# A change to a kernel

A Trainium2 kernel in raw Bass for eight cores. Each change is traced through the code before it is run; then its result is given, and at the end why.

## The inputs

From the reference program:

~~~python
D_MODEL = 1024
BATCH = 1
SEQ = 1024
DEPTH = 1
HY_WIDTH = 768
HY_ORDER = 2
HY_SHORT_CONV = 3
HY_EMB_DIM = 33
HY_FILTER_HIDDEN = 64
HY_FAST_DECAY = 0.3
HY_SLOW_DECAY = 1.5
HY_DECAY_TARGET = 1e-2
HY_MOD_SHIFT = 0.0
HEAD_DIM = 64
HEADS_PER_GROUP = 8
DILATED_GROUPS = ((128, 1), (512, 4), (2048, 16))
N_GROUPS = 3
AT_HEADS = N_GROUPS * HEADS_PER_GROUP
AT_QKV = AT_HEADS * HEAD_DIM
AT_WIDTH = HEADS_PER_GROUP * HEAD_DIM
BAND_BLOCK = 64
NORM_EPS = 1e-6
NEG_INF = -1e30
IN_COLS = 3 * HY_WIDTH + HY_WIDTH + 3 * AT_QKV + AT_WIDTH + 2 * D_MODEL
kernel_name = 'hybrid_hyena_dilated_attn_encoder_block'
_drawn_inputs = setup_inputs
def setup_inputs(seed: int = 0) -> dict:
    key = jax.random.key(seed)
    ks = jax.random.split(key, 20)
    f32 = jnp.float32
    def nrm(k, shape, scale):
        return jax.random.normal(k, shape, f32) * scale
    return {
        'x': nrm(ks[0], (BATCH, SEQ, D_MODEL), 1.0),
        'norm_g': 1.0 + nrm(ks[1], (DEPTH, D_MODEL), 0.05),
        'w_in': nrm(ks[2], (DEPTH, D_MODEL, IN_COLS), D_MODEL ** -0.5),
        'b_in': nrm(ks[3], (DEPTH, IN_COLS), 0.02),
        'conv_w': nrm(ks[4], (DEPTH, HY_SHORT_CONV, 3 * HY_WIDTH), HY_SHORT_CONV ** -0.5),
        'conv_b': nrm(ks[5], (DEPTH, 3 * HY_WIDTH), 0.02),
        'hf_w1': nrm(ks[6], (DEPTH, HY_EMB_DIM, HY_FILTER_HIDDEN), HY_EMB_DIM ** -0.5),
        'hf_b1': nrm(ks[7], (DEPTH, HY_FILTER_HIDDEN), 0.02),
        'hf_w2': nrm(ks[8], (DEPTH, HY_FILTER_HIDDEN, HY_FILTER_HIDDEN), HY_FILTER_HIDDEN ** -0.5),
        'hf_b2': nrm(ks[9], (DEPTH, HY_FILTER_HIDDEN), 0.02),
        'hf_w3': nrm(ks[10], (DEPTH, HY_FILTER_HIDDEN, HY_FILTER_HIDDEN), HY_FILTER_HIDDEN ** -0.5),
        'hf_b3': nrm(ks[11], (DEPTH, HY_FILTER_HIDDEN), 0.02),
        'hf_w4': nrm(ks[12], (DEPTH, HY_FILTER_HIDDEN, HY_ORDER * 2 * HY_WIDTH), 0.02),
        'hf_freq': 1.0 + nrm(ks[13], (DEPTH, HY_FILTER_HIDDEN), 0.05),
        'hy_skip': nrm(ks[14], (DEPTH, HY_ORDER, HY_WIDTH), 0.1),
        'q_norm_g': 1.0 + nrm(ks[15], (DEPTH, HEAD_DIM), 0.05),
        'k_norm_g': 1.0 + nrm(ks[16], (DEPTH, HEAD_DIM), 0.05),
        'w_hy_out': nrm(ks[17], (DEPTH, HY_WIDTH, D_MODEL), HY_WIDTH ** -0.5),
        'w_at_out': nrm(ks[18], (DEPTH, AT_WIDTH, D_MODEL), AT_WIDTH ** -0.5),
        'w_out': nrm(ks[19], (DEPTH, D_MODEL, D_MODEL), D_MODEL ** -0.5),
    }
def setup_inputs(seed=0):
    import zlib
    import numpy as np
    out = dict(_drawn_inputs(seed))
    spreads = {}
    factors = {'hf_b1': 4.566,
     'hf_b2': 4.061,
     'hf_b3': 3.887,
     'q_norm_g': 8.0,
     'k_norm_g': 8.0,
     'hf_freq': 2.681}
    for name, (base, spread) in spreads.items():
        noise = np.random.default_rng([zlib.crc32(name.encode()), seed]).standard_normal(out[name].shape)
        drawn = base * np.exp(spread * noise) if base else spread * noise
        out[name] = jnp.asarray(drawn.astype(out[name].dtype))
    for name, factor in factors.items():
        out[name] = (out[name] * factor).astype(out[name].dtype)
    return out
~~~

## The kernel

This version passes the check below. Parts that the changes do not touch are left out, as marked.

~~~python
from contextlib import ExitStack
import concourse.bass as bass
from concourse import mybir
F32 = mybir.dt.float32
F32R = mybir.dt.float32r
ACT = mybir.ActivationFunctionType
ALU = mybir.AluOpType
CORES = 8
P = 128
D = 1024
S = 1024
KT = D // P
HY = 768
HYT = HY // P
# ... lines 15 to 20 stand in the diff
COL_QKV = 4 * HY
# ... lines 22 to 25 left out
OWN_STEP = 4
# ... lines 27 to 33 left out
N_KEYS = 1024
NAT_A = 768
NAT_B = S - NAT_A
NJ, NM = 8, 16
CH = 128
CHUNKS = HY // CH
class Arena:
    def __init__(self, nc, start, end):
        self.nc, self.at, self.end = nc, start, end
    def take(self, name, shape, dt=F32):
        n = 4
        for d in shape[1:]:
            n *= d
        t = self.nc.alloc_sbuf_tensor_at(name, shape, dt, offset=self.at)
        self.at += (n + 31) // 32 * 32
        assert self.at <= self.end, (name, self.at, self.end)
        return t
def sems(ctx, nc, *names):
    return [ctx.enter_context(nc.semaphore(n)) for n in names]
class Panels:
    ELEMS = 2048
    def __init__(self, ctx, nc, name, arena, sources, raw, more=None):
        self.sources = sources
        self.raw = [arena.take(f"{name}_raw{b}", [P, self.ELEMS]) for b in range(raw)]
        if more:
            self.raw.append(more.take(f"{name}_raw{raw}", [P, self.ELEMS]))
        self.n_raw = len(self.raw)
        self.split = [arena.take(f"{name}_split{b}", [P, 2, self.ELEMS], F32R) for b in range(2)]
        self.name, self.wide_from = name, len(sources)
        self.loaded = sems(ctx, nc, *[f"{name}_loaded{b}" for b in range(self.n_raw)])
        self.high_done, self.low_done = sems(ctx, nc, f"{name}_high", f"{name}_low")
# ... lines 65 to 76 left out
    def high(self, act, u, free=None):
# ... lines 78 to 87 left out
def columns(w, first, width, k0=0, k1=None):
# ... lines 89 to 91 left out
def normalise(nc, ps, keep, arena, io):
# ... lines 93 to 95 left out
    NT, RING = len(tiles), 6
# ... lines 97 to 102 left out
        x_in = sems(ctx, nc, *[f"x_in{t}" for t in range(RING)])
        gain_in, table_in, scale_in, rows_clear, rows_ready, cols_full, cols_kept, gains_ready = sems(
            ctx, nc, "gain_in", "table_in", "scale_in", "rows_clear", "rows_ready", "cols_full", "cols_kept", "gains_ready")
        squared, mean_done, root_done, rstd_done, scaled, turned, x_high, x_low = sems(
            ctx, nc, "squared", "mean_done", "root_done", "rstd_done", "x_scaled", "x_turned", "x_high", "x_low")
        bank = lambda t: ps[:, 2 * (t % 3):2 * (t % 3) + 2, :].rearrange("p a (k n) -> p (a k) n", n=P)
# ... lines 109 to 218 left out
    xa, xb, xe, panels = keep["xa"], keep["xb"], keep["xe"], keep["panels"]
# ... lines 220 to 223 left out
    gate = arena.take("hy_gate", [P, 2, P])
# ... lines 225 to 233 left out
        proj_done, bank_free, z_clear, z_ready, conv_step, conv_done, turned, tok_ready, gate_ready, mul_done = sems(
            ctx, nc, "proj_done", "bank_free", "z_clear", "z_ready", "conv_step", "conv_done", "turned", "tok_ready",
            "gate_ready", "mul_done")
# ... lines 237 to 409 left out
def in_panels(w):
    out = [columns(w, first, 256) for first in range(0, 4 * HY, 256)]
    out += [columns(w, first_column(kind, g) + 256 * h, 256) for kind in "kq" for g in range(GROUPS) for h in range(2)]
    for kind, n in ROW_JOBS:
# ... lines 414 to 420 stand in the diff
    sqr = later.take("qk_squares", [P, 2, WINDOW])
    root = later.take("qk_root", [P, 2, WINDOW])
# ... lines 423 to 448 left out
    with ExitStack() as ctx:
# ... lines 450 to 464 left out
        with nc.Block() as block:
            @block.sync
# ... lines 467 to 472 stand in the diff
                for job, (kind, n) in enumerate(ROW_JOBS):
# ... lines 474 to 476 left out
                    pool.dma_start(bias[:], io["b_in"][0][first:first + 512].partition_broadcast(P)).then_inc(bias_in, 16)
# ... lines 478 to 560 left out
            def _(dve):
# ... lines 562 to 577 left out
                for job, (kind, n) in enumerate(ROW_JOBS):
# ... lines 579 to 582 left out
                    for i in range(first_row[job], first_row[job + 1]):
                        dst = val[:, i, :] if kind == "v" else gate_of(n)
                        dve.wait_ge(row_full, i + 1)
                        dve.tensor_tensor(dst, ps[:, i % 8, :], bias[:], ALU.add).then_inc(row_kept, 1)
EVEN, ODD = (0, 2, 4, 6), (1, 3, 5, 7)
# ... lines 588 to 594 stand in the diff
        self.spectra = low.take("spectra", [P, 3, 4, 2, 2 * CH])
        at_scores = low.at - 8 * N_KEYS
# ... lines 597 to 641 stand in the diff
    step("turn", 0)
    step("taps", 0, 1)
# ... lines 644 to 655 left out
    step("score", 4)
    step("taps", 1, 0)
# ... lines 658 to 704 stand in the diff
    def of(n, name, *args):
        if 0 <= n < CHUNKS:
# ... lines 707 to 746 left out
def step_counts():
    order, nth, seen = {}, {}, {}
# ... lines 749 to 752 left out
    def latest(step, name, *args):
        same = lambda s: s[0] == name and all(a is None or a == b for a, b in zip(args, s[1:]))
        return max([nth[s] for s in order if same(s) and order[s] < order[step]], default=0)
# ... lines 756 to 758 left out
def attend_and_mix(nc, ps, keep, high, mix, panels):
    k_t, q_t, val, at_gate, ident, stat = keep["k_t"], keep["q_t"], keep["val"], keep["at_gate"], keep["sq"][:, 0, :], keep["stat"]
    o_high, o_low = keep["o_parts"]
    sc, og, p_t, p_short, dist = mix.scores, mix.out_gated, mix.p_t, mix.p_short, mix.dist
    h_t, x2g = keep["h_t"], keep["x2g"]
# ... lines 764 to 779 stand in the diff
# ... lines 780 to 782 left out
    flat = lambda ap: ap.rearrange("p a c -> p (a c)") if len(ap.shape) == 3 else ap.rearrange("p a b c -> p (a b c)")
# ... lines 784 to 787 left out
    kept = lambda c: slice(0, 2) if c % 2 == 0 else slice(0, 3, 2)
    nth, latest = step_counts()
    y_count = lambda i: 2 * i + (i + 3) // 4
    with ExitStack() as ctx:
        zero_full, zero_ready, taps_full, row_cleared, taps_ready, folded_ready, f_full, f_kept, k_full, k_kept = sems(
            ctx, nc, "zero_full", "zero_ready", "taps_full", "row_cleared", "taps_ready", "folded_ready", "f_full", "f_kept", "k_full",
            "k_kept")
        sc_full, sc_ready, neg_ready, exp_done, pt_full, pt_kept, pv_done, rden_ready, o_ready, ot_full, ot_high, ot_low = sems(
# ... lines 796 to 802 stand in the diff
        own_full, own_kept, own_done, y_ready, y_high_done, y_low_done = sems(
            ctx, nc, "own_full", "own_kept", "own_done", "y_ready", "y_high_done", "y_low_done")
        def regroup_class(eng, c, o, n, classes):
# ... lines 806 to 816 stand in the diff
                eng.wait_ge(r_full, 2 * c)
            for j in range(NJ):
                if j in classes:
                    eng.dma_start(flat(back[:, j:j + 1]), mid_t[class_rows(j)].rearrange("q m c -> q (m c)")).then_inc(back_in[j], 16)
        def regroup_filter(eng, c, n, j):
            eng.wait_ge(f_kept, 4 * c + n + 1)
            if n == 0 and c:
                eng.wait_ge(k_full, 8 * c)
            eng.dma_start(filt[class_rows(j)].rearrange("q m o c -> q (m o c)"), flat(stage_f[:, j])).then_inc(sent_f[j], 16)
# ... lines 826 to 846 stand in the diff
                    if s == 1:
                        regroup_time(sync, c, EVEN)
# ... lines 849 to 860 stand in the diff
                def taps(c, n):
                    at = 4 * c + n
                    pool.wait_ge(taps_ready, at + 1)
# ... lines 864 to 878 left out
            def _(pe):
                def score(e):
                    rows, pair = slice(64 * (e % 2), 64 * (e % 2) + 64), e // 2
                    if e:
                        pe.wait_ge(sc_ready, e)
                    for g, (first, width) in enumerate(KEYS):
                        for a in range(first, first + width, 512) if g == 0 else (first,):
                            b = min(first + width, (a // 512 + 1) * 512)
                            last = pe.matmul(ps[:, 2 + a // 512, a % 512:a % 512 + b - a], q_t[rows, pair, g, :],
                                             k_t[rows, pair, a:b], start=True, stop=True)
                    last.then_inc(sc_full, 1)
# ... lines 890 to 898 left out
                def weigh(e):
# ... lines 900 to 905 left out
                    last.then_inc(pv_done, 1)
                def out():
                    pe.wait_ge(o_ready, 2)
                    for j in range(PAIRS):
# ... lines 910 to 928 stand in the diff
                        pe.wait_ge(taps_ready, latest(step, "taps"))
                        pe.wait_ge(d_kept, latest(step, "first", None, 0, 0))
# ... lines 931 to 935 left out
                def filter(c, n):
# ... lines 937 to 951 left out
                def spectrum(c, g):
# ... lines 953 to 955 left out
                    step = ("spectrum", c, g)
                    if c == 0:
                        pe.wait_ge(taps_ready, latest(step, "taps"))
                        pe.wait_ge(f_kept, latest(step, "filter"))
                    else:
                        pe.wait_ge(d_kept, latest(step, "first", None, 0, 1))
                    if g >= 2:
# ... lines 963 to 968 left out
                def first(c, o, n):
                    step = ("first", c, o, n)
                    if o:
# ... lines 972 to 978 stand in the diff
                    elif o == 0:
                        pe.wait_ge(f_kept, latest(step, "filter"))
                        pe.wait_ge(k_kept, latest(step, "spectrum"))
# ... lines 982 to 987 left out
                    last.then_inc(d_full, 1)
                def second(c, o, g):
# ... lines 990 to 996 stand in the diff
                        pe.wait_ge(prod_done, at - 2)
                    for r in range(2):
                        for side in range(2):
                            out = ps[half(side), 4 + g % 2, r * 2 * CH:(r + 1) * 2 * CH]
                            if g or side:
                                last = pe.matmul(out, m2(2 if side else 1, r), mids[o][:, 4 * g + side:4 * g + side + 3:2, :], start=True, stop=True)
                            else:
                                pe.matmul(out[:, 0:CH], m2(0, r), mids[o][:, 0, :], start=True, stop=True)
                                last = pe.matmul(out[:, CH:2 * CH], m2(1, r), mids[o][:, 2, :], start=True, stop=True)
                    last.then_inc(x_full, 1)
# ... lines 1007 to 1026 left out
                def last_product(c, n):
# ... lines 1028 to 1031 left out
                    if n == 0:
                        pe.wait_ge(i_kept, latest(step, "inverse"))
                    else:
                        pe.wait_ge(prod_done, latest(step, "second"))
                        pe.wait_ge(y_ready, latest(step, "own_last"))
                    for j in range(4 * n, 4 * n + 4):
                        pe.wait_ge(back_in[j], 16 * (c + 1))
                    for j0 in (4 * n, 4 * n + 2):
                        for h in range(2):
                            for j in (j0, j0 + 1):
                                for t in range(2):
# ... lines 1043 to 1045 left out
                def own(c):
# ... lines 1047 to 1071 left out
            def _(act):
                def score(e):
                    act.wait_ge(neg_ready, e + 1)
                    act.activation(sc[:, e % 2, :], sc[:, e % 2, :], ACT.Exp, bias=stat[:, 1, e:e + 1], scale=HEAD_SLOPE ** (e + 1),
                                   accum_out=stat[:, 2, e:e + 1]).then_inc(exp_done, 1)
# ... lines 1077 to 1082 left out
                def out():
                    act.wait_ge(ot_full, 1)
                    act.activation(o_high[:].rearrange("p a n -> p (a n)"), ps[:, 7, :], ACT.Copy).then_inc(ot_high, 1)
                def filter(c, n):
# ... lines 1087 to 1091 left out
                    act.activation(stage_f[:, 2 * n:2 * n + 2].rearrange("p j h o c -> p h j (o c)"),
# ... lines 1093 to 1100 stand in the diff
                        act.wait_ge(ot_full, 1)
                    act.activation(spectra[:, kept(c), g // 2, :, (g % 2) * CH:(g % 2 + 1) * CH].rearrange("p o r c -> p r o c"),
                                   ps[:, spectrum_bank(c, g), :].rearrange("p (r o c) -> p r o c", r=2, o=2), ACT.Copy).then_inc(k_kept, 1)
# ... lines 1104 to 1113 stand in the diff
                    if s == 0 and c:
                        for j in range(NJ):
                            act.wait_ge(back_in[j], 16 * c)
                    act.activation(mid_t[:, 8 * s:8 * s + 8].rearrange("p (m h) c -> p h m c", h=2),
                                   ps[:, 6:8, :].rearrange("p h (m c) -> p h m c", m=4), ACT.Copy).then_inc(i_kept, 1)
                def own(c):
                    act.wait_ge(own_full, c + 1)
                    if c:
                        act.wait_ge(own_done, c)
                    act.activation(own_rows[:].rearrange("p (h a) n -> p h (a n)", h=2), ps[:, 6:8, 0:2 * CH], ACT.Copy).then_inc(own_kept, 1)
                def own_last(c):
# ... lines 1125 to 1128 left out
                do = dict(score=score, turn=turn, out=out, filter=filter, spectrum=spectrum, first=first, inverse=inverse, own=own, own_last=own_last)
                all_steps(lambda name, *a: do[name](*a) if name in do else None)
            @block.vector
            def _(dve):
                def score(e):
                    if e == 0:
                        dve.wait_ge(mix.dist_in, 16)
                    dve.wait_ge(sc_full, e + 1)
                    if e >= 2:
                        dve.wait_ge(pt_full, e - 1)
                    dve.tensor_tensor_reduce(sc[:, e % 2, :], ps[:, 2:4, :].rearrange("p a n -> p (a n)"), dist[:], 1.0, -3e38, ALU.add, ALU.max,
                                             stat[:, 0, e:e + 1]).then_inc(sc_ready, 1)
                    dve.wait_ge(sc_ready, e + 1)
                    dve.tensor_scalar(stat[:, 1, e:e + 1], stat[:, 0, e:e + 1], -HEAD_SLOPE ** (e + 1), None, ALU.mult).then_inc(neg_ready, 1)
                def turn(e):
                    dve.wait_ge(pt_full, e + 1)
# ... lines 1145 to 1151 stand in the diff
                    dve.wait_ge(pv_done, HEADS)
                    dve.tensor_tensor(og[:].rearrange("p (e d) -> p e d", d=HD), ps[:, 7, :].rearrange("p (e d) -> p e d", d=HD),
# ... lines 1154 to 1172 stand in the diff
                    t = tapped[:, n % 2]
                    op = dve.tensor_tensor(t.rearrange("p d j o c -> p (d j) o c"), ps[:, 0:2, :].rearrange("p d (j o c) -> p (d j) o c", j=2, o=2),
                                           dec[:, n].unsqueeze(2).to_broadcast([P, 4, 2, CH]), ALU.mult)
                    if n:
                        op.then_inc(taps_ready, 1)
                    else:
# ... lines 1179 to 1186 stand in the diff
                    dve.wait_ge(x_full, at)
                    if g == 0:
                        dve.wait_ge(k_kept, 8 * c + 8)
                    if at > 2:
                        dve.wait_ge(y_done, y_count(at - 2))
                    prod = prods[:, at % 2]
                    dve.tensor_tensor(prod.rearrange("p (x k) n -> p x k n", x=2),
                                      ps[:, 4 + g % 2, :].rearrange("p (x n) -> p x n", x=2).unsqueeze(2).to_broadcast([P, 2, 2, 2 * CH]),
                                      spec.unsqueeze(1).to_broadcast([P, 2, 2, 2 * CH]), ALU.mult).then_inc(prod_done, 1)
                    dve.wait_ge(prod_done, at)
                    if o == 0:
                        dve.wait_ge(own_full, latest(("second", c, o, g), "own"))
                    else:
                        dve.wait_ge(i_full, latest(("second", c, o, g), "inverse", None, g // 2))
                    dve.tensor_tensor(ybuf[:, g, 0], prod[:, 0], prod[:, 3], ALU.subtract).then_inc(y_done, 1)
                    dve.tensor_tensor(ybuf[:, g, 1], prod[:, 1], prod[:, 2], ALU.add).then_inc(y_done, 1)
                    if g == 0:
                        dve.wait_ge(y_done, y_count(at) - 1)
                        dve.tensor_copy(ybuf[0:1, 0, :, 0:CH], prod[0:1, 0:4:3, 0:CH]).then_inc(y_done, 1)
# ... lines 1206 to 1215 left out
                def own_last(c):
# ... lines 1217 to 1220 left out
                    dve.wait_ge(y_high_done, c + 1)
# ... lines 1222 to 1228 stand in the diff
    return [columns(w, 0, D, k, k + 2) for w in (w_at, w_hy, w_out) for k in range(0, w.shape[0] // P, 2)]
def merge(nc, ps, keep, panels, arena, io, out):
    ident, mix = keep["sq"][:, 0, :], keep["mix"]
    m_high, m_low = [arena.take(f"merged_{n}", [P, KT, P], F32R) for n in ("high", "low")]
    parts = {"at": keep["o_parts"], "hy": keep["y_parts"], "out": (m_high, m_low)}
    merged = arena.take("merged", [P, D])
    branch = arena.take("branch", [P, D])
    x_own = arena.take("x_own", [P, D])
    N_U = len(panels.sources)
    jobs = [("at", 0, PAIRS // 2), ("hy", PAIRS // 2, HYT // 2), ("out", PAIRS // 2 + HYT // 2, KT // 2)]
    with ExitStack() as ctx:
        x_in, product_done, panel_used, at_gated, hy_gated, merged_ready, turned, m_high_done, m_low_done, o_ready, stored = sems(
            ctx, nc, "x_own_in", "up_done", "up_panel_used", "at_gated", "hy_gated", "merged_ready", "m_turned", "m_high_done",
            "m_low_done", "o_ready", "stored")
        with nc.Block() as block:
            @block.sync
            def _(sync):
                for u in range(EARLY, N_U):
                    panels.load(sync, u)
                sync.dma_start(x_own[:], io["x_ext"][OWN:OWN + P, :]).then_inc(x_in, 16)
                sync.wait_ge(o_ready, 1)
# ... lines 1250 to 1280 left out
            def _(dve):
# ... lines 1282 to 1301 left out
                dve.tensor_tensor(x_own[:], bank(2), x_own[:], ALU.add).then_inc(o_ready, 1)
def program(nc, io, out):
    v_tok = nc.dram_tensor("v_tok_d", (CHUNKS, P, NJ * CH), F32).ap()
    x1_tok = nc.dram_tensor("x1_tok_d", (CHUNKS, P, NJ * CH), F32).ap()
    end = nc.sbuf_usable_end
    end_in = (end - 4 * Panels.ELEMS) // 64 * 64
    with ExitStack() as ctx:
        ps = ctx.enter_context(nc.psum_tensor("psum", [P, 8, 512], F32))
        base = (nc.sbuf_base + 63) // 64 * 64
        kept = Arena(nc, base, end)
        keep = {"sq": kept.take("squares_sb", [P, 2, P]), "cols_in": kept.take("cols_in", [P, NB_IN]),
                "cols_p": kept.take("cols_p", [P, ROWS_P]), "eps": kept.take("eps_sb", [P, 1]),
                "q_gain": kept.take("q_gain", [P, PAIRS]), "stat": kept.take("softmax_stat", [P, 4, HEADS]),
                "x2g": kept.take("x2_gated", [P, HYT, P]), "h_t": kept.take("h_t", [P, S])}
        written_later = kept.at
# ... lines 1317 to 1323 left out
        after = main.at
        keep["xb"] = [main.take(f"xb_{n}", [P, KT, NAT_B], F32R) for n in ("high", "low")]
        normalise(nc, ps, keep, Arena(nc, main.at, end_in), io)
        hyena_in(nc, ps, keep, Arena(nc, main.at, end_in), io, v_tok, x1_tok)
# ... lines 1328 to 1340 stand in the diff
        assert EARLY * panels.ELEMS == 2 * NM * CH + NJ * 2 * 2 * CH and panels.n_raw == 2 * EARLY
        attend_and_mix(nc, ps, keep, Arena(nc, after_gates, end), mix, panels)
        merge(nc, ps, keep, panels, last, io, out)
def transform_tables():
    import math
    import numpy as np
    f32 = np.float32
# ... lines 1348 to 1352 left out
    def inverse(k1, c, n):
# ... lines 1354 to 1406 left out
        cols = np.concatenate([np.nonzero(jj == j)[0] for j in (r, r + 4)])
# ... lines 1408 to 1421 left out
    decay = np.exp(-(t[:, None] * deltas[None, :]).astype(f32).astype(np.float64))
    order_back = (length - order) % length
    z_t = np.concatenate([z[order].T, z[order_back].T], 1)
    decay[0] = 0.0
    decay = np.stack([decay[o].reshape(4, 2, 128, 6, 128) for o in (order, order_back)]).transpose(4, 3, 1, 0, 2, 5).reshape(6, 128, 2048)
# ... lines 1427 to 1438 left out
    dist = np.concatenate([near, 4 * np.abs(i - k1), 4 * np.abs(i - k2)], 1)
# ... lines 1440 to 1454 left out
    w4 = given["hf_w4"][0].reshape(HD, 2, 2, HY)
    common["w4_zero"] = w4[:, :, 0].reshape(HD, 2 * HY)
    maps = []
    for core in range(CORES):
        back, r = divmod(core, OWN_STEP)
        x = given["x"][0][::-1] if back else given["x"][0]
        own = OWN_STEP * np.arange(S // OWN_STEP) + r
# ... lines 1462 to 1470 left out
    io = {k[3:]: nc.dram_tensor(k, a.shape, _mybir.dt.from_np(a.dtype), kind="ExternalInput").ap() for k, a in maps[0].items()}
# ... lines 1472 to 1475 left out
    for core in range(CORES):
        back, r = divmod(core, OWN_STEP)
        own = OWN_STEP * np.arange(P) + r
        y[0, S - 1 - own if back else own] = results[core]["out_rows"]
    return y
~~~

## The check

Each version is built for the chip and then run in the instruction-level simulator with its race detector on. The run must end, and the outputs must be finite and agree with the reference within bounds. A version can fail by a data race, a semaphore race, a deadlock, NaN or inf, wrong values, a read of memory that it has not written, or a refusal by the build. The simulator fills memory that was never written with NaN and refuses most reads of bytes that still belong to an earlier tile.

## Change 1, to the kernel above

~~~diff
--- before.py
+++ after.py
@@ -15,6 +15,7 @@
 HD = 64
 HEADS = 8
 HEAD_SLOPE = 0.5
+ZERO_PARTS = 3
 PAIRS = 4
 GROUPS = 3
 COL_GATE_HY = 3 * HY
@@ -414,7 +415,7 @@
         first = first_column("v", n) if kind == "v" else COL_GATE_AT + 512 * n
         out += [columns(w, first, 512, k0, k0 + 4) for k0 in (0, 4)]
     return out
-def own_inputs(nc, ps, keep, arena, later, io):
+def own_inputs(nc, ps, keep, arena, later, io, mix):
     xa, xe, panels, sq, cols_in, cols_p = keep["xa"], keep["xe"], keep["panels"], keep["sq"], keep["cols_in"], keep["cols_p"]
     k_t, q_t, val = keep["k_t"], keep["q_t"], keep["val"]
     bias = arena.take("row_bias", [P, 512])
@@ -467,6 +468,7 @@
             def _(sync):
                 for u in range(U_QK + panels.n_raw, UNTIL):
                     panels.load(sync, u)
+                mix.load_early(sync, panels)
             @block.gpsimd
             def _(pool):
                 pool.memset(eps[:], EPS).then_inc(eps_ready, 1)
@@ -588,7 +590,7 @@
 def class_rows(j):
     return slice(4 * (j % 2) + j // 2, P, NJ)
 class MixInputs:
-    def __init__(self, ctx, nc, low, io, v_tok, x1_tok):
+    def __init__(self, ctx, nc, low, early, io, v_tok, x1_tok):
         self.io, self.v_tok, self.x1_tok = io, v_tok, x1_tok
         self.filt = low.take("filter_mid", [P, NM, 2, CH])
         self.stage_f = low.take("stage_filter", [P, NJ, 2, 2, CH])
@@ -597,45 +599,57 @@
         self.folded = low.take("filter_folded", [P, 4, 2, 2, CH])
         self.dec = low.take("decay_chunk", [P, 4, 4, CH])
         self.tapped = low.take("filter_taps", [P, 2, 2, 2, 2, CH])
-        at_mid = low.at
-        self.mid_a = low.take("data_mid_a", [P, NM, CH])
+        at_w4 = low.at
+        self.w4 = low.take("w4_all", [P, 2, HY])
+        self.x1 = low.take("x1_chunk", [P, NJ, CH])
         self.v = low.take("v_chunk", [P, NJ, CH])
-        at_x1 = low.at
-        self.x1 = low.take("x1_chunk", [P, NJ, CH])
         self.dft = low.take("dft_sb", [P, 23, P])
         self.inv_own1 = low.take("inv_own1", [P, 4, 32])
         self.inv_own2 = low.take("inv_own2", [P, 4, P])
-        self.w4 = low.take("w4_all", [P, 2, HY])
+        self.mid_a = low.take("data_mid_a", [P, NM, CH])
         at_y = low.at
         self.ybuf = low.take("y_spectrum", [P, 4, 2, 2 * CH])
-        over = Arena(nc, at_y, low.at)
-        self.w4z = over.take("w4_zero", [HD + 1, 2 * HY])
-        self.p_short = over.take("probs_t_short", [P, 2, 2, P])
+        at_own = low.at
+        self.own_rows = low.take("own_rows", [P, 4, P])
+        self.zero = low.take("zero_taps", [P, 2, 2 * CH])
+        assert at_w4 == early[0]
+        self.w4z = Arena(nc, early[1], early[1] + 4 * Panels.ELEMS).take("w4_zero", [HD + 1, 2 * HY])
+        self.dist = Arena(nc, early[2], early[2] + 4 * Panels.ELEMS).take("distances", [P, N_KEYS])
+        self.p_short = Arena(nc, at_own, low.at).take("probs_t_short", [P, 2, 2, P])
         self.scores = Arena(nc, at_scores, at_scores + 8 * N_KEYS).take("scores", [P, 2, N_KEYS])
         self.out_gated = Arena(nc, at_scores, at_scores + 8 * N_KEYS).take("out_gated", [P, 512])
-        self.p_t = Arena(nc, at_mid, low.at).take("probs_t", [P, 2, NJ, P])
-        self.dist = Arena(nc, at_x1, low.at).take("distances", [P, N_KEYS])
-        self.dft_in, self.w4_in, self.dec_in, self.v_in, self.x1_in, self.dist_in = sems(ctx, nc, "dft_in", "w4_in", "dec_in", "v_in", "x1_in", "dist_in")
-    def load_dec(self, eng, c):
-        eng.dma_start(self.dec[:].rearrange("p a b c -> p (a b c)"), self.io["decay"][c]).then_inc(self.dec_in, 16)
+        self.p_t = Arena(nc, at_y, at_own).take("probs_t", [P, 2, NJ, P])
+        self.dft_in, self.w4_in, self.zero_in, self.v_in, self.x1_in, self.dist_in = sems(ctx, nc, "dft_in", "w4_in", "zero_in", "v_in", "x1_in", "dist_in")
+        self.dec_in = sems(ctx, nc, *[f"dec_in{n}" for n in range(4)])
+    def load_dec(self, eng, c, n):
+        eng.dma_start(self.dec[:, n].rearrange("p b c -> p (b c)"), self.io["decay"][c][:, 4 * CH * n:4 * CH * (n + 1)]).then_inc(self.dec_in[n], 16)
     def load_v(self, eng, c):
         eng.dma_start(self.v[:].rearrange("p j c -> p (j c)"), self.v_tok[c].rearrange("(a b) n -> b a n", b=8)).then_inc(self.v_in, 16)
     def load_x1(self, eng, c):
         eng.dma_start(self.x1[:].rearrange("p j c -> p (j c)"), self.x1_tok[c].rearrange("(a b) n -> b a n", b=8)).then_inc(self.x1_in, 16)
-    def load_first(self, eng):
+    def load_early(self, eng, panels):
+        last = len(panels.sources)
+        eng.wait_ge(panels.low_done, last - 2)
+        eng.dma_start(self.w4z[0:HD], self.io["w4_zero"]).then_inc(self.zero_in, 16)
+        eng.dma_start(self.w4z[HD:HD + 1], self.io["hy_skip"].rearrange("a o c -> a (o c)")).then_inc(self.zero_in, 16)
+        eng.wait_ge(panels.low_done, last - 1)
         eng.dma_start(self.dist[:], self.io["alibi"]).then_inc(self.dist_in, 16)
-        eng.dma_start(self.w4z[0:HD], self.io["w4_zero"]).then_inc(self.w4_in, 16)
-        eng.dma_start(self.w4z[HD:HD + 1], self.io["hy_skip"].rearrange("a o c -> a (o c)")).then_inc(self.w4_in, 16)
+        eng.wait_ge(panels.low_done, last)
         for d in range(2):
             eng.dma_start(self.w4[64 * d:64 * d + HD], self.io["hf_w4"].rearrange("k (o d c) -> k d o c", o=2, d=2)[:, d]).then_inc(self.w4_in, 16)
-        self.load_dec(eng, 0)
+    def load_first(self, eng, zero_ready):
+        self.load_dec(eng, 0, 0)
+        self.load_dec(eng, 0, 1)
         eng.dma_start(self.dft[:], self.io["dft"]).then_inc(self.dft_in, 16)
-        self.load_v(eng, 0)
+        self.load_dec(eng, 0, 2)
+        self.load_dec(eng, 0, 3)
         eng.dma_start(self.inv_own1[:], self.io["inv_own1"]).then_inc(self.dft_in, 16)
         eng.dma_start(self.inv_own2[:], self.io["inv_own2"]).then_inc(self.dft_in, 16)
+        eng.wait_ge(zero_ready, 2 * ZERO_PARTS)
+        self.load_v(eng, 0)
 def attention_steps(step):
+    step("zero", 0)
     step("score", 0)
-    step("zero", 0)
     step("zero", 1)
     step("score", 1)
     step("taps", 0, 0)
@@ -658,47 +672,50 @@
     step("turn", 3)
     step("taps", 1, 1)
     step("weigh", 2)
+    step("first", 0, 0, 0)
+    step("score", 5)
+    step("first", 0, 0, 1)
+    step("turn", 4)
     step("spectrum", 0, 0)
     step("spectrum", 0, 1)
-    step("score", 5)
+    step("weigh", 3)
     step("spectrum", 0, 2)
     step("spectrum", 0, 3)
-    step("turn", 4)
-    step("filter", 1, 0)
-    step("weigh", 3)
+    step("score", 6)
     step("spectrum", 0, 4)
     step("spectrum", 0, 5)
-    step("score", 6)
-    step("taps", 1, 2)
     step("turn", 5)
     step("spectrum", 0, 6)
     step("spectrum", 0, 7)
     step("weigh", 4)
+    step("filter", 1, 0)
+    step("score", 7)
+    step("taps", 1, 2)
+    step("turn", 6)
     step("filter", 1, 1)
-    step("score", 7)
+    step("weigh", 5)
     step("taps", 1, 3)
-    step("turn", 6)
-    step("first", 0, 0, 0)
-    step("weigh", 5)
-    step("first", 0, 0, 1)
     step("turn", 7)
     step("filter", 1, 2)
     step("weigh", 6)
+    step("filter", 1, 3)
     step("weigh", 7)
-    step("filter", 1, 3)
-    step("taps", 2, 0)
-    step("out")
+    step("gate")
 def lead_steps(step):
     step("second", 0, 0, 0)
     step("second", 0, 0, 1)
-    step("taps", 2, 1)
+    step("out")
+    step("first", 1, 0, 0)
+    step("first", 1, 0, 1)
+    step("taps", 2, 0)
     step("inverse", 0, 0)
     step("second", 0, 0, 2)
     step("second", 0, 0, 3)
-    step("first", 1, 0, 0)
-    step("first", 1, 0, 1)
+    step("taps", 2, 1)
+    step("spectrum", 1, 0)
+    step("spectrum", 1, 1)
     step("inverse", 0, 1)
-    for g in range(8):
+    for g in range(2, 8):
         step("spectrum", 1, g)
 def mix_period(step, k):
     c, b, f, e = k, k + 1, k + 2, k + 3
@@ -764,16 +781,15 @@
     y_high, y_low = keep["y_parts"]
     dft, inv_own1, inv_own2, spectra, ybuf, filt = mix.dft, mix.inv_own1, mix.inv_own2, mix.spectra, mix.ybuf, mix.filt
     v, x1, dec, w4, w4z, tapped, stage_f, folded = mix.v, mix.x1, mix.dec, mix.w4, mix.w4z, mix.tapped, mix.stage_f, mix.folded
-    dft_in, w4_in, dec_in, v_in, x1_in = mix.dft_in, mix.w4_in, mix.dec_in, mix.v_in, mix.x1_in
-    own_rows = high.take("own_rows", [P, 4, P])
-    stage_d = high.take("stage_data", [P, NJ, 2, CH])
+    dft_in, w4_in, zero_in, dec_in, v_in, x1_in = mix.dft_in, mix.w4_in, mix.zero_in, mix.dec_in, mix.v_in, mix.x1_in
+    own_rows, zero = mix.own_rows, mix.zero
+    stages = [high.take(f"stage_data_{n}", [P, NJ, 2, CH]) for n in "ab"]
     mids = (mix.mid_a, high.take("data_mid_b", [P, NM, CH]))
     mid_t = high.take("data_mid_t", [P, NM, CH])
     back = high.take("data_back", [P, NJ, 2, CH])
     u = high.take("u_chunk", [P, NJ, CH])
     prods = high.take("products", [P, 2, 4, 2 * CH])
     y_own = high.take("y_own", [P, P])
-    zero = high.take("zero_taps", [1, 2, HY])
     half = lambda t: slice(64 * t, 64 * t + 64)
     m1 = lambda j, h, t: dft[half(t), j, half(h)]
     m2 = lambda kind, c: dft[:, 8 + kind, half(c)]
@@ -796,7 +812,7 @@
             ctx, nc, "sc_full", "sc_ready", "neg_ready", "exp_done", "pt_full", "pt_kept", "pv_done", "rden_ready", "o_ready",
             "ot_full", "ot_high", "ot_low")
         sent_f = sems(ctx, nc, *[f"sent_f{j}" for j in range(NJ)])
-        sent_d = sems(ctx, nc, *[f"sent_d{j}" for j in range(NJ)])
+        sent_d = [sems(ctx, nc, *[f"sent_{'ab'[o]}{j}" for j in range(NJ)]) for o in range(2)]
         back_in = sems(ctx, nc, *[f"back_in{j}" for j in range(NJ)])
         d_full, d_kept, x_full, prod_done, y_done, i_full, i_kept, r_full, r_used = sems(
             ctx, nc, "d_full", "d_kept", "x_full", "prod_done", "y_done", "i_full", "i_kept", "r_full", "r_used")
@@ -806,11 +822,9 @@
             eng.wait_ge(d_kept, nth["first", c, o, n])
             if n == 0 and c:
                 eng.wait_ge(x_full, nth["second", c - 1, o, 3])
-            elif n == 0 and o == 0:
-                eng.wait_ge(pv_done, HEADS)
             for j in range(4 * n, 4 * n + 4):
                 if j in classes:
-                    eng.dma_start(mids[o][class_rows(j)].rearrange("q m c -> q (m c)"), flat(stage_d[:, j:j + 1])).then_inc(sent_d[j], 16)
+                    eng.dma_start(mids[o][class_rows(j)].rearrange("q m c -> q (m c)"), flat(stages[o][:, j:j + 1])).then_inc(sent_d[o][j], 16)
         def regroup_time(eng, c, classes):
             eng.wait_ge(i_kept, 2 * c + 2)
             if c:
@@ -826,21 +840,25 @@
         with nc.Block() as block:
             @block.sync
             def _(sync):
-                def score(e):
-                    if e + 1 == HEADS:
-                        sync.wait_ge(sc_ready, HEADS)
-                        mix.load_x1(sync, 0)
+                def gate():
+                    sync.wait_ge(zero_ready, 2 * ZERO_PARTS)
+                    mix.load_x1(sync, 0)
                 def taps(c, n):
-                    if n == 3 and c + 1 < CHUNKS:
-                        sync.wait_ge(taps_ready, 4 * c + 4)
-                        mix.load_dec(sync, c + 1)
-                def last(c, n):
                     if n == 1 and c + 1 < CHUNKS:
-                        sync.wait_ge(r_used, 2 * c + 2)
-                        mix.load_x1(sync, c + 1)
+                        sync.wait_ge(taps_ready, 4 * c + 2)
+                        mix.load_dec(sync, c + 1, 0)
+                        mix.load_dec(sync, c + 1, 1)
+                def second(c, o, g):
+                    if o == 1 and g == 1:
+                        if c + 1 < CHUNKS:
+                            sync.wait_ge(r_used, 2 * c + 2)
+                            mix.load_x1(sync, c + 1)
+                        if c + 3 < CHUNKS:
+                            sync.wait_ge(d_full, nth["first", c + 2, 0, 1])
+                            mix.load_v(sync, c + 3)
                 def first(c, o, n):
                     regroup_class(sync, c, o, n, EVEN)
-                    if o == 0 and n == 1 and c + 1 < CHUNKS:
+                    if o == 0 and n == 1 and c < 2:
                         sync.wait_ge(d_full, nth["first", c, 0, 1])
                         mix.load_v(sync, c + 1)
                 def inverse(c, s):
@@ -849,12 +867,16 @@
                 def filter(c, n):
                     regroup_filter(sync, c, n, 2 * n)
                 def spectrum(c, g):
+                    if c + 1 < CHUNKS and g == 0:
+                        sync.wait_ge(taps_ready, 4 * c + 4)
+                        mix.load_dec(sync, c + 1, 2)
+                        mix.load_dec(sync, c + 1, 3)
                     if c + 1 == CHUNKS and g == 7:
                         sync.wait_ge(k_full, 8 * CHUNKS)
                         for u in range(EARLY):
                             panels.load(sync, u)
-                do = dict(score=score, taps=taps, last=last, first=first, inverse=inverse, filter=filter, spectrum=spectrum)
-                mix.load_first(sync)
+                do = dict(gate=gate, taps=taps, second=second, first=first, inverse=inverse, filter=filter, spectrum=spectrum)
+                mix.load_first(sync, zero_ready)
                 all_steps(lambda name, *a: do[name](*a) if name in do else None)
             @block.gpsimd
             def _(pool):
@@ -910,19 +932,21 @@
                         last = pe.transpose(ps[:, 7, j * P:(j + 1) * P], og[:, j * P:(j + 1) * P], ident)
                     last.then_inc(ot_full, 1)
                 def zero_taps(o):
-                    pe.wait_ge(w4_in, 16 * 4)
+                    pe.wait_ge(zero_in, 16 * 2)
                     if o:
-                        pe.wait_ge(zero_ready, o)
+                        pe.wait_ge(zero_ready, ZERO_PARTS * o)
                     pe.matmul(ps[0:1, 0, :], h_t[0:HD, 0:1], w4z[0:HD, HY * o:HY * o + 512], start=True, stop=True)
                     pe.matmul(ps[0:1, 1, 0:HY - 512], h_t[0:HD, 0:1], w4z[0:HD, HY * o + 512:HY * (o + 1)], start=True, stop=True).then_inc(zero_full, 1)
                 def beside_heads(step):
-                    pe.wait_ge(zero_ready, 2)
+                    pe.wait_ge(zero_ready, 2 * ZERO_PARTS)
                     pe.wait_ge(taps_ready, latest(step, "taps"))
                     pe.wait_ge(f_kept, latest(step, "filter"))
                     pe.wait_ge(k_kept, latest(step, "spectrum"))
                     pe.wait_ge(d_kept, latest(step, "first"))
                 def taps(c, n):
                     step = ("taps", c, n)
+                    if (c, n) == (0, 0):
+                        pe.wait_ge(w4_in, 16 * 2)
                     if c < 2 or (c, n) == (2, 0):
                         beside_heads(step)
                     else:
@@ -972,7 +996,9 @@
                         pe.wait_ge(r_used, 2 * c + n + 1)
                     elif n == 0:
                         pe.wait_ge(v_in, 16 * (c + 1))
-                    if o == 0 and c == 0:
+                    if o == 0 and c == 1 and n == 1:
+                        pe.wait_ge(sc_ready, HEADS)
+                    if o == 0 and (c == 0 or (c, n) == (1, 0)):
                         beside_heads(step)
                     elif o == 0 and n == 0:
                         pe.wait_ge(taps_ready, latest(step, "taps"))
@@ -990,7 +1016,7 @@
                     at = nth["second", c, o, g]
                     if g == 0:
                         for j in range(NJ):
-                            pe.wait_ge(sent_d[j], 16 * ((nth["first", c, o, 1]) // 2))
+                            pe.wait_ge(sent_d[o][j], 16 * (c + 1))
                         if o == 0:
                             pe.wait_ge(d_kept, latest(("second", c, o, g), "first", None, 1, 1))
                     if at > 2:
@@ -1093,8 +1119,8 @@
                                    ps[:, filter_bank(c):filter_bank(c) + 2, :].rearrange("p h (j n) -> p h j n", j=2), ACT.Copy).then_inc(f_kept, 1)
                 def spectrum(c, g):
                     act.wait_ge(k_full, 8 * c + g + 1)
-                    if c and g == 0:
-                        act.wait_ge(prod_done, nth["second", c - 1, 0, 3])
+                    if c and g % 2 == 0:
+                        act.wait_ge(prod_done, nth["second", c - 1, 0, g // 2])
                     if c >= 2:
                         act.wait_ge(prod_done, nth["second", c - 2, 1, g // 2])
                     if c == 1 and g == 0:
@@ -1104,10 +1130,10 @@
                 def first(c, o, n):
                     at = nth["first", c, o, n]
                     act.wait_ge(d_full, at)
-                    if at > 2:
+                    if c:
                         for j in range(4 * n, 4 * n + 4):
-                            act.wait_ge(sent_d[j], 16 * ((at - 1) // 2))
-                    act.activation(stage_d[:, 4 * n:4 * n + 4].rearrange("p j h c -> p h j c"),
+                            act.wait_ge(sent_d[o][j], 16 * c)
+                    act.activation(stages[o][:, 4 * n:4 * n + 4].rearrange("p j h c -> p h j c"),
                                    ps[:, first_bank(c, o, n):first_bank(c, o, n) + 2, :].rearrange("p h (j c) -> p h j c", j=4), ACT.Copy).then_inc(d_kept, 1)
                 def inverse(c, s):
                     act.wait_ge(i_full, 2 * c + s + 1)
@@ -1145,7 +1171,7 @@
                     if e >= 2:
                         dve.wait_ge(pv_done, e - 1)
                     dve.tensor_copy(p_t[:, e % 2, 4:8, :].rearrange("p a n -> p (a n)")[:, 0:P * (len(WHOLE) - 4)], ps[:, 5, 0:P * (len(WHOLE) - 4)]).then_inc(pt_kept, 1)
-                def out():
+                def gate():
                     dve.wait_ge(exp_done, HEADS)
                     dve.reciprocal(stat[:, 3, :], stat[:, 2, :]).then_inc(rden_ready, 1)
                     dve.wait_ge(rden_ready, 1)
@@ -1154,19 +1180,21 @@
                                       stat[:, 3, :].unsqueeze(2).to_broadcast([P, HEADS, HD]), ALU.mult).then_inc(o_ready, 1)
                     dve.wait_ge(o_ready, 1)
                     dve.tensor_tensor(og[:], og[:], at_gate[:], ALU.mult).then_inc(o_ready, 1)
+                def out():
                     dve.wait_ge(ot_high, 1)
                     dve.tensor_tensor(o_low[:].rearrange("p a n -> p (a n)"), ps[:, 7, :], o_high[:].rearrange("p a n -> p (a n)").bitcast(F32),
                                       ALU.subtract).then_inc(ot_low, 1)
                 def zero_taps(o):
                     if o == 0:
-                        dve.wait_ge(w4_in, 16 * 4)
+                        dve.wait_ge(zero_in, 16 * 2)
                     dve.wait_ge(zero_full, o + 1)
-                    dve.tensor_tensor(zero[0:1, o], ps[0:1, 0:2, :].rearrange("p a n -> p (a n)")[:, 0:HY], w4z[HD:HD + 1, HY * o:HY * (o + 1)],
-                                      ALU.add).then_inc(zero_ready, 1)
+                    for i in range(ZERO_PARTS):
+                        cols = slice(2 * CH * i, 2 * CH * (i + 1))
+                        dve.tensor_tensor(zero[32 * i:32 * i + 1, o], ps[0:1, 0:2, :].rearrange("p a n -> p (a n)")[:, cols],
+                                          w4z[HD:HD + 1, HY * o + 2 * CH * i:HY * o + 2 * CH * (i + 1)], ALU.add).then_inc(zero_ready, 1)
                 def taps(c, n):
                     at = 4 * c + n
-                    if n == 0:
-                        dve.wait_ge(dec_in, 16 * (c + 1))
+                    dve.wait_ge(dec_in[n], 16 * (c + 1))
                     dve.wait_ge(taps_full, at + 1)
                     if at >= 2:
                         dve.wait_ge(folded_ready, 2 * at - 2)
@@ -1179,8 +1207,9 @@
                         op.then_inc(row_cleared, 1)
                         dve.wait_ge(row_cleared, c + 1)
                         if c == 0:
-                            dve.wait_ge(zero_ready, 2)
-                        dve.tensor_copy(t[0:1, 0, 0], zero[0:1, :, c * CH:(c + 1) * CH]).then_inc(taps_ready, 1)
+                            dve.wait_ge(zero_ready, 2 * ZERO_PARTS)
+                        at_row, at_col = 32 * (c // 2), CH * (c % 2)
+                        dve.tensor_copy(t[0:1, 0, 0], zero[at_row:at_row + 1, :, at_col:at_col + CH]).then_inc(taps_ready, 1)
                 def second(c, o, g):
                     at = nth["second", c, o, g]
                     spec = spectra[:, (1 + c % 2) if o else 0, g]
@@ -1222,7 +1251,7 @@
                     dve.tensor_tensor(y_low[:, c, :], y_own[:], y_high[:, c, :].bitcast(F32), ALU.subtract).then_inc(y_low_done, 1)
                     if c + 2 == CHUNKS:
                         panels.low(dve, 0)
-                do = dict(score=score, turn=turn, out=out, zero=zero_taps, taps=taps, second=second, last=last_product, own_last=own_last)
+                do = dict(score=score, turn=turn, gate=gate, out=out, zero=zero_taps, taps=taps, second=second, last=last_product, own_last=own_last)
                 all_steps(lambda name, *a: do[name](*a) if name in do else None)
 EARLY = 4
 def out_panels(w_at, w_hy, w_out):
@@ -1328,13 +1357,14 @@
         own = Arena(nc, after, end_in)
         keep["mix"] = own.take("mixing_gates", [P, 2 * D])
         after_gates = own.at
-        keep["at_gate"] = own.take("attention_gate", [P, 512])
         keep["k_t"] = own.take("keys_t", [P, PAIRS, N_KEYS])
         keep["q_t"] = own.take("queries_t", [P, PAIRS, GROUPS, P])
         keep["val"] = own.take("values", [P, NV, 512])
+        keep["at_gate"] = own.take("attention_gate", [P, 512])
         keep["panels"].widen(Arena(nc, start, after), BASE_PANELS + len(qkv_tiles()) // 2 + 2, 3)
-        own_inputs(nc, ps, keep, own, Arena(nc, written_later, kept.at), io)
-        mix = MixInputs(ctx, nc, Arena(nc, start, after), io, v_tok, x1_tok)
+        raw_at = after - 4 * Panels.ELEMS * (2 + 2 * 2)
+        mix = MixInputs(ctx, nc, Arena(nc, start, after), (raw_at, raw_at + 4 * Panels.ELEMS, end_in), io, v_tok, x1_tok)
+        own_inputs(nc, ps, keep, own, Arena(nc, written_later, kept.at), io, mix)
         last = Arena(nc, start, after)
         sources = out_panels(io["w_at_out"], io["w_hy_out"], io["w_out"])
         panels = Panels(ctx, nc, "wout", last, sources, len(sources) - 1)
~~~

### Trace

1. The hunks in order:
- `ZERO_PARTS = 3`.
- `own_inputs` gains `mix`. Its sync queue ends with `load_early`.
- `MixInputs` is laid out anew: `w4`, `x1`, `v`, `dft`, inverses, `mid_a`, `ybuf`, `own_rows`, `zero`; the overlays `w4z`, `dist`, `p_short`, `p_t` move to other bytes. `dec_in` becomes four semaphores and `zero_in` is new.
- `attention_steps` moves `first(0,0,*)` ahead of all `spectrum(0,*)`. `out` splits into `gate` and `out`. `lead_steps` is reordered.
- `attend_and_mix` gets two stage buffers and `sent_d` per order. Sync gets new load points for `dec`, `v`, `x1`.
- PE changes `zero_taps`, `beside_heads`, `taps`, `first`, `second`. Act changes the waits of `spectrum` and `first`. DVE changes `gate`, `zero_taps`, `taps`.
- `program` puts `at_gate` after `val` and builds `mix` before `own_inputs`.

2. Space in `low`. filt 16384, stage_f 16384, spectra 24576, folded 8192, dec 8192, tapped 8192 put `at_w4` at 81920. Then w4 6144, x1 4096, v 4096, dft 11776, inverses 512 + 2048, mid_a 8192, ybuf 8192, own_rows 2048, zero 2048 add 49152, ending at 131072. `raw_at` is `after` minus 6 × 8192 = 49152, so `assert at_w4 == early[0]` holds exactly when the arena ends at `after`. If the assert passes, the fit is exact. The size of `main` is left out.

3. Space in `high`. Old: 2048 + 8192 + 8192 + 8192 + 8192 + 4096 + 8192 + 512 + 6144 = 53760. New: two stages 16384, mid_b, mid_t, back 24576, u 4096, prods 8192, y_own 512 = 53760. No growth.

4. Does `w4z` clash? It covers 8192 to 14336 past `at_w4`; `x1` covers 6144 to 10240 and `v` 10240 to 14336. Both loads follow `zero_ready >= 6`, and `zero_taps` increments 3 per order, the last at 6. `p_t` (8192 bytes) fills `ybuf`; `p_short` (2048) fills `own_rows` and misses `zero`. `dist` starts at `end_in`. Which panel sits in which raw buffer is decided in the `Panels` lines left out; the waits `last - 2`, `last - 1`, `last` release the slots in turn.

5. Are the zero rows legal? Parts i = 0, 1, 2 write `zero` at partitions 0, 32, 64, 256 columns each, 768 in all. Chunk c reads row `32 * (c // 2)`, column `CH * (c % 2)`; c = 5 gives 64 and 128. Each add has one PSUM input and one SBUF input, so the Trainium skill's rule against two PSUM inputs is kept.

6. `dec` quarters: `load_dec(c+1, 0)` and 1 wait `taps_ready >= 4c+2`; 2 and 3 wait `4c+4` at `spectrum(c,0)`. For c = 0, `taps(1,2)` comes after `spectrum(0,0)`, so nothing waits on a load still behind it. Each quarter has its own semaphore, so no mixed count arises.

7. Stage a now lies on `k_t` bytes 0 to 8192, pairs 0 and 1, heads 0 to 3. `first(0,0,0)` follows `score(4)` on PE, and act waits `d_full` before writing, so those heads are read. Stage b takes pairs 2 and 3 only at `first(0,1,*)`, after every score. `mid_a` no longer shares bytes with `p_t`, which lets `pv_done` go from `regroup_class`.

8. `sent_d[o][j] >= 16 * (c+1)` in `second` and `16 * c` in act's `first` match one increment per chunk and order. In the lead, sync and pool wait in `first(1,0,0)` for `x_full` of `second(0,0,3)`. PE ahead of that passes `taps(2,0)`; in that step DVE wants `folded_ready >= 14`, which is folds 0 to 6, already on pool's queue. No cycle is seen there.

9. Act's `spectrum` now waits per `g // 2`; slot `g // 2` is what `second(c-1,0,g//2)` reads, ending with `prod_done`. That matches.

10. PSUM under the new attention order. Scores hold banks 2 and 3, taps and zero banks 0 and 1, turn includes bank 5, the weighted values bank 7. `first(0,0,n)` calls `beside_heads`, which waits on zero, taps, filter, spectrum and earlier first: the set that shares banks 0 and 1. The lambdas `first_bank` and `spectrum_bank` are left out, but these waits place both in the shared pair.

11. The new order is `first(0,0,0)`, `score(5)`, `first(0,0,1)`, `turn(4)`, `spectrum(0,0)`. Does `spectrum(0,0)` wait for act to empty the banks of `first(0,0,1)`? The PE code is unchanged: for `c == 0`, `pe.wait_ge(taps_ready, latest(step, "taps"))` and `pe.wait_ge(f_kept, latest(step, "filter"))`. The `d_kept` wait stands only in the `else`, for c >= 1. `if g >= 2:` does not reach g = 0 or 1. In the old order every `spectrum(0,*)` preceded `first(0,0,0)`, so no such wait was needed.

12. Could another PE wait cover it? `taps_ready` is a DVE count and the latest `f_kept` is `filter(0,3)`, which act finished before `first(0,0,0)`. `turn(4)` needs the exponentials of head 4; act issues `score(4)` ahead of `first(0,0,*)`, so that count is reached without `d_kept` at 2. `score(5)` precedes `first(0,0,1)` on PE. Lines 953 to 955 stand before the step and are left out; the printed waits contain nothing on `d_kept`.

13. The consequence: PE may write bank 0 with `spectrum(0,0)`, and bank 1 with `spectrum(0,1)`, while act's `activation(stages[0]...)` still reads `first(0,0,1)`. The Trainium skill's PSUM page says two engines on one bank and quadrant at once collide, and nothing stalls them. PE's issue order does not order act's read.

14. Remaining places. `filter(1,0)` waits through `beside_heads`-style counts or is left out; `first(1,0,0)` takes `beside_heads`, and `first(1,0,1)` adds `sc_ready >= 8`. `og` overlays score buffer 0, last read by head 6, and `gate` waits `pv_done >= 8`. `out` waits `o_ready >= 2` before writing bank 7. `spectrum(1,0)` on act waits `ot_full` before overwriting `og`'s bytes. All close.

15. Weighing: layout and counts hold as far as printed. The fault met first is the unordered pair, PE `spectrum(0,0)` write against act's `first(0,0,1)` read in PSUM banks 0 and 1. The race detector should report it before any wrong value reaches an output. The residual doubt is the unseen bank lambdas and three hidden lines. The forecast is a data race.

Verdict before the run: it fails with a data race (chance of passing: 14 in 100).

### Result

The version failed with a data race.

~~~text
PsumBankConflict: PSUM bank conflict (core 0): Activation READ(psum) and the earlier PE WRITE(psum) both use PSUM bank 0, partitions 0-31, and nothing orders them: the earlier instruction is PE instruction #2579 and engine Activation is only synchronized with PE instructions through #2567.
Prior Instruction I-4882 :  PE Matmult out=[dt.float32@psum_set+256:[[4096, 64], [1, 256]]] in=[dt.float32@filter_mid_2306_set:[[4096, 128], [1, 256]], dt.float32@dft_sb_2315_set+1088:[[2944, 128], [1, 64]]] start_tensor_calc=True stop_tensor_calc=True tile_size=(128, 64) tile_position=(0, 0) 
Current Instruction I-6979 : ACT Activation wait:S[d_full]>=2 out=[dt.float32@stage_data_a_4080_set+1024:[[2048, 128], [128, 2], [256, 4], [1, 128]]] in=[dt.float32@psum_set:[[4096, 128], [1, 1024]], 0, 1, 0] func=ActivationFunctionType.Copy  update:S[d_kept]++1
~~~

## Trying a fix

Step 11 found it: `d_full>=2` marks act's copy of `first(0,0,1)`, reading from PSUM bank 0 into `stage_data_a`. PE #2579 is the `filter_mid` matmul of `spectrum(0,0)`, writing bank 0; nothing on PE ahead of it waits for `d_kept` to reach 2. The moved steps need that wait for c = 0.

~~~diff
--- before.py
+++ after.py
@@ -981,4 +981,5 @@
                     if c == 0:
                         pe.wait_ge(taps_ready, latest(step, "taps"))
+                        pe.wait_ge(d_kept, latest(step, "first"))
                         pe.wait_ge(f_kept, latest(step, "filter"))
                     else:
~~~

For every `spectrum(0, g)` the count is 2, so act's read of both banks ends before PE writes them. Act reaches that copy before any spectrum copy and needs only steps that stand ahead of `spectrum(0,0)`, so no cycle arises. Later filter and taps steps stand behind the same wait. The risk is a second fault hidden behind this one: the reordered lead, the two stage buffers, or sync's `load_v` for chunk c + 3, which rest partly on left-out period lines. Chance of passing: 77 in 100.

The patched version stopped with an error in the simulator.

~~~text
RuntimeError: Attempt to wait on semaphore #126 o_ready but uncleared and last updated by x_low
~~~

### A second try, on top of the first

The bank conflict is gone, and a second fault that it hid shows. Semaphore #126, named `o_ready`, was last updated as `x_low` and never cleared, so freed numbers are reused. The change holds 12 more: `dec_in` 4 for 1, `zero_in` 1, `sent_d` 16 for 8. The unchanged kernel shows no reuse. `x_low` is the last name `normalise` prints and, in an `ExitStack`, likely the first freed; `o_ready` is the last but one that `merge` takes. So fresh numbers likely run out two short, for `o_ready` and `stored`. To avoid the reuse, the repair must save two. The `dec` quarters load in pairs, so one semaphore per pair, waited for at its full total of 32 per chunk, saves them and leaves the split sends of the two stages alone.

~~~diff
--- before.py
+++ after.py
@@ -621,7 +621,7 @@
         self.p_t = Arena(nc, at_y, at_own).take("probs_t", [P, 2, NJ, P])
         self.dft_in, self.w4_in, self.zero_in, self.v_in, self.x1_in, self.dist_in = sems(ctx, nc, "dft_in", "w4_in", "zero_in", "v_in", "x1_in", "dist_in")
-        self.dec_in = sems(ctx, nc, *[f"dec_in{n}" for n in range(4)])
+        self.dec_in = sems(ctx, nc, *[f"dec_in{n}" for n in range(2)])
     def load_dec(self, eng, c, n):
-        eng.dma_start(self.dec[:, n].rearrange("p b c -> p (b c)"), self.io["decay"][c][:, 4 * CH * n:4 * CH * (n + 1)]).then_inc(self.dec_in[n], 16)
+        eng.dma_start(self.dec[:, n].rearrange("p b c -> p (b c)"), self.io["decay"][c][:, 4 * CH * n:4 * CH * (n + 1)]).then_inc(self.dec_in[n // 2], 16)
     def load_v(self, eng, c):
         eng.dma_start(self.v[:].rearrange("p j c -> p (j c)"), self.v_tok[c].rearrange("(a b) n -> b a n", b=8)).then_inc(self.v_in, 16)
@@ -1196,5 +1196,5 @@
                 def taps(c, n):
                     at = 4 * c + n
-                    dve.wait_ge(dec_in[n], 16 * (c + 1))
+                    dve.wait_ge(dec_in[n // 2], 32 * (c + 1))
                     dve.wait_ge(taps_full, at + 1)
                     if at >= 2:
~~~

Both loads of a pair are issued before the DVE step that waits for them, and the next chunk's pair only after `taps_ready` shows that this wait has passed, so no uncounted increment is unordered and no cycle arises. Two names fewer should give `o_ready` and `stored` fresh numbers. The count of two rests on the inferred order of freeing; more names may be short. The run had reached `merge` if that reading holds, so few hidden faults remain. Chance of passing: 80 in 100.

The patched version passed the check.

The bank conflict is gone and the build, the race detector and the outputs pass; the patched version was not run on a chip. Pairing `dec_in` adds order: `taps(0,0)` now waits for quarter 1 as well. "The unchanged kernel shows no reuse" is inferred from its pass, which shows that no wait there met a reused number left uncleared, not that no number was reused. That `merge` owned the failing `o_ready`, and that numbers ran out "two short", were guesses: `attend_and_mix` also names an `o_ready`. The pass shows only that saving two is enough.

## Why change 1 failed

The rule that decides the first fault is in the message and on the Trainium skill's PSUM page: two engines on one bank and quadrant need an order. Before the change these lines were protected by the step list, in which every `spectrum(0,*)` preceded `first(0,0,0)`.

The second fault has its own rule, taken from the simulator's message: a wait on a reused semaphore number that another name last updated and left uncleared is refused. The change took 12 names more, which likely exhausted the fresh numbers. With 10 more the run passed, so the unchanged kernel likely had the room that the change used up. Which block owned `o_ready`, and how freed numbers are handed out, is not shown.

A chip would be exposed to the first fault too (not run): that page says a collision gives wrong data and status 1004, and PE could also overwrite unread values. For the second, a count left in a reused semaphore could let a wait pass early; this was not run either.

The trace in hindsight. Steps 11 and 13 decided the first fault. Step 10's placing of both steps in the shared pair was a guess, since `first_bank` and `spectrum_bank` are left out; the message confirms banks 0 and 1 for the first and bank 0 for the spectrum. Step 13's `spectrum(0,1)` in bank 1 is still not shown. The result also settles the doubt of steps 12 and 15 about the hidden lines: they hold no wait that orders this pair. Step 1 listed the new semaphores, and steps 6 and 8 checked the counts of `dec_in` and `sent_d`, but no step added up how many names the version holds, which the second fault turned on. Steps 4, 12 and 14 rest in part on left-out lines; the patched version's pass showed no fault there.

To carry over. When a schedule list is reordered over shared PSUM banks, check for each step whose predecessors changed that its waits cover every other engine's access to the same bank and quadrant by the steps now ahead of it, including special branches such as `c == 0`. When a change adds or splits semaphores, total the names as well as the counts.
